# A change to a kernel

A Trainium2 kernel in raw Bass. Each change is traced through the code before it is run; then its result is given, and at the end why.

## The inputs

From the reference program:

~~~python
D_MODEL = 1024
BATCH = 1
SEQ = 1024
DEPTH = 1
D_MIX = D_MODEL
RWKV_HEADS = 8
RWKV_HEAD_DIM = 64
D_RWKV = RWKV_HEADS * RWKV_HEAD_DIM
DECAY_RANK = 64
ICLR_RANK = 64
GATE_RANK = 128
D_SHIFT = 3 * D_RWKV + DECAY_RANK + ICLR_RANK + GATE_RANK
S5_GROUP_CH = 16
D_S5 = D_MIX - D_RWKV
S5_GROUPS = D_S5 // S5_GROUP_CH
S5_STATE = 64
D_IN = D_SHIFT + D_S5
N_MEM = 256
XATTN_HEADS = 4
XATTN_HEAD_DIM = D_MODEL // XATTN_HEADS
N_EXPERT_GROUPS = 4
EXPERTS_PER_GROUP = 8
N_EXPERTS = N_EXPERT_GROUPS * EXPERTS_PER_GROUP
EXPERT_TOP_K = 2
D_EXPERT = 512
MOE_BLOCK = 128
RMS_EPS = 1e-6
GN_EPS = 64e-5
L2_EPS = 1e-12
kernel_name = "hybrid_rwkv7_s5_memxattn_hiermoe"
~~~

The reference program's inputs, by name, type and shape:

~~~text
x: float32 [1, 1024, 1024]
mem: float32 [1, 256, 1024]
norm_mix_w: float32 [1, 1024]
w_in: float32 [1, 1024, 2304]
mu_shift: float32 [1, 1792]
w0: float32 [1, 512]
w_decay_up: float32 [1, 64, 512]
a0: float32 [1, 512]
w_iclr_up: float32 [1, 64, 512]
w_gate_up: float32 [1, 128, 512]
k_k: float32 [1, 512]
k_a: float32 [1, 512]
r_k: float32 [1, 8, 64]
ln_x_w: float32 [1, 512]
ln_x_b: float32 [1, 512]
s5_lam_re: float32 [1, 32, 64]
s5_lam_im: float32 [1, 32, 64]
s5_log_dt: float32 [1, 32]
s5_b_re: float32 [1, 32, 64, 16]
s5_b_im: float32 [1, 32, 64, 16]
s5_c_re: float32 [1, 32, 16, 64]
s5_c_im: float32 [1, 32, 16, 64]
s5_d: float32 [1, 32, 16]
w_glu: float32 [1, 512, 512]
b_glu: float32 [1, 512]
w_mix_out: float32 [1, 1024, 1024]
norm_xattn_w: float32 [1, 1024]
norm_mem_w: float32 [1, 1024]
w_q: float32 [1, 1024, 1024]
w_k: float32 [1, 1024, 1024]
w_v: float32 [1, 1024, 1024]
w_o: float32 [1, 1024, 1024]
norm_moe_w: float32 [1, 1024]
w_router_group: float32 [1, 1024, 4]
b_router_group: float32 [1, 4]
w_router_expert: float32 [1, 4, 1024, 8]
b_router_expert: float32 [1, 4, 8]
w_exp_gate: float32 [1, 32, 1024, 512]
w_exp_up: float32 [1, 32, 1024, 512]
w_exp_down: float32 [1, 32, 512, 1024]
norm_final_w: float32 [1024]
~~~

## The kernel

This version passes the check below. Parts that the changes do not touch are left out, as marked.

~~~python
from contextlib import ExitStack
import concourse.bass as bass
import numpy as np
from concourse import mybir
F32 = mybir.dt.float32
I32 = mybir.dt.int32
U32 = mybir.dt.uint32
ALU = mybir.AluOpType
ACT = mybir.ActivationFunctionType
AX_X = mybir.AxisListType.X
ds = bass.ds
P = 128
D = 1024
T = 1024
KT = D // P
TT = T // P
HEADS, HD = 8, 64
J = HEADS * HD // P
CH = 64
NC = T // CH
# ... lines 21 to 41 left out
NROWS = _at
def program(nc, I, out, stop=99):
    ctx = ExitStack()
    with ctx:
        def sb(name, shape, dt=F32):
            return ctx.enter_context(nc.sbuf_tensor(name, shape, dt))
        sems = {}
        def sem(name):
            if name not in sems:
# ... lines 51 to 57 stand in the diff
            "pool_marks": ["consts_a", "consts_b", "reset_a", "reset_b", "bd_zero", "toe_zero", "router_consts"],
        }
        def once(event):
            return next((name, events.index(event) + 1) for name, events in ONCE.items() if event in events)
        def reach(event):
            return sem(once(event)[0]), 1
        def reached(event):
            return sem(once(event)[0]), once(event)[1]
        arena = sb("arena", [P, 50 * 1024])
        def unit(a, n=1):
            return arena[:, a * 1024:(a + n) * 1024]
        ident = sb("ident", [P, P])
# ... lines 70 to 73 left out
        lmask = sb("lmask", [P, 6, HD])
# ... lines 75 to 78 left out
        omka = sb("omka", [P, J])
        rkc = sb("rkc", [P, J, 2])
        small = sb("small", [P, 64])
        banks = [ctx.enter_context(nc.psum_tensor(f"bank{i}", [P, 512], F32)) for i in range(8)]
# ... lines 83 to 90 left out
        AR = unit(26, 8).rearrange("p (j c x) -> p j c x", j=J, c=NC)
        BK = unit(34, 8).rearrange("p (j c x) -> p j c x", j=J, c=NC)
# ... lines 93 to 99 left out
        SHIFTED = [12, 13] + [4 * kind + j for j in range(J) for kind in range(3)]
# ... lines 101 to 107 left out
        avecs = [unit(32 if j < J - 1 else 12) for j in range(J)]
        tmps = [unit(33 if j < J - 1 else 13) for j in range(J)]
        gcol = sb("gcol", [P, NC, J])
        wdi = unit(46)[:, 128:640]
        wgu = unit(42)[:, 0:512]
        resets = [unit(40 if j < J - 1 else 14) for j in range(J)]
        Vt = unit(4, 4).rearrange("p (i c) -> p i c", i=TT)
        Gt = unit(0, 4).rearrange("p (i c) -> p i c", i=TT)
        rks = sb("rks", [P, TT, HEADS])
        Yt = unit(16, 4).rearrange("p (i c) -> p i c", i=TT)
        def half(u, i):
            return unit(u + i // 2)[:, 512 * (i % 2):512 * (i % 2) + 512]
# ... lines 120 to 125 stand in the diff
        PM = [unit(8 + i).rearrange("p (h x) -> p h x", h=HEADS) for i in range(4)]
        TTbd = [jx(half(12, i)) for i in range(4)]
        LTbd = [jx(half(15, i)) for i in range(2)]
        Xbd = [jx(half(22, i)) for i in range(2)]
        TS = [half(23, i).rearrange("p (a j x) -> p a j x", a=2, j=J) for i in range(2)]
# ... lines 131 to 137 stand in the diff
                  (3, 0): (1, 0), (3, 1): (1, 1), (4, 0): (1, 2), (4, 1): (1, 3)}
        def pairs(eng, pair):
            pair(eng, -1, 1, True, False)
            with eng.Fori(0, 3) as i:
                pair(eng, i * 2, 0, True, True)
                pair(eng, i * 2 + 1, 1, True, True)
            pair(eng, 6, 0, True, True)
            pair(eng, 7, 1, False, True)
        gtmp = unit(42, 4)
# ... lines 147 to 257 left out
        def _(pool):
# ... lines 259 to 266 left out
            step(pool.memset(ident[:, :], 0.0))
            keep(ident[:, :], ALU.not_equal, 0, [[-1, P]], 1, 1.0)
# ... lines 269 to 274 left out
            pool.nop().then_inc(*reach("consts_a"))
# ... lines 276 to 280 left out
            step(pool.memset(lmask[:, :, :], 0.0))
            for h in (0, 64):
# ... lines 283 to 286 left out
                for lv in range(6):
                    m = 1 << lv
                    v = lmask[h:h + 64, lv, :].rearrange("p (b x) -> p b x", x=2 * m)
# ... lines 290 to 292 left out
            pool.nop().then_inc(*reach("consts_b"))
            pool.wait_ge(sem("w1_evac"), 8)
            pool.dma_start(d_w1, unit(26, 4)).then_inc(sem("s5_stored"), 16)
            pool.wait_ge(*reached("w2_ready"))
            pool.dma_start(d_w2, w2all).then_inc(sem("s5_stored"), 16)
            pool.wait_ge(*reached("trig_ready"))
            pool.dma_start(d_trig, unit(38, 4)).then_inc(sem("s5_stored"), 16)
            pool.wait_ge(*reached("kk_ready"))
# ... lines 301 to 303 left out
            for event, unit_ in (("reset_a", resets[0]), ("reset_b", resets[J - 1])):
                if event == "reset_a":
                    pool.wait_ge(sem("s5_stored"), 64)
                else:
                    pool.wait_ge(sem("elem_done"), J - 1)
                step(pool.memset(unit_, 1.0))
                step(pool.memset(unit_.rearrange("p (c x) -> p c x", x=CH)[:, :, 0:1], 0.0))
                pool.sem_inc(*reach(event))
# ... lines 312 to 318 stand in the diff
            pool.wait_ge(*reached("states_done"))
            step(pool.memset(Toe, 0.0))
            pool.sem_inc(*reach("toe_zero"))
            pool.wait_ge(sem("x_attn"), 4 + 2 * TT)
            for v, pat, base in ((io32, [[1, NE]], 0), (io4b, [[1, NG]], 8), (io8b, [[1, EPG]], 16), (io128, [[P, NE]], 0),
                                 (ioM, [[P, 7]], P), (ioO, [[1, OVER]], 0)):
                step(pool.iota(v, pat, base=base, channel_multiplier=0, allow_small_or_imprecise_dtypes=True))
            step(pool.iota(tokid, [[P, TT]], base=0, channel_multiplier=1))
            step(pool.memset(zint, 0))
            pool.sem_inc(*reach("router_consts"))
# ... lines 329 to 337 left out
            def gather_block(s, n, ns, lead):
                idx_loaded, xb_loaded = (sem("idx_loaded0"), sem("xb_loaded0")) if s == 0 else (sem("idx_loaded1"), sem("xb_loaded1"))
                pool.wait_ge(sem("xT_ps"), n * 2 + 2 * lead)
                pool.dma_start(idx[s], d_slot[ds(n * P, P), :]).then_inc(idx_loaded, 16)
# ... lines 342 to 362 left out
        def _(sp):
# ... lines 364 to 366 left out
            for name, (a, k) in ROWS.items():
                src = I[name][0]
                if name == "r_k":
                    src = src.rearrange("(j h) c -> j (h c)", j=J)
# ... lines 371 to 381 left out
            sp.dma_start(d_y[NE * P:SLOTS, :].rearrange("(b p) d -> p b d", p=P),
                         zeros.rearrange("p (o d) -> p o d", o=1).to_broadcast((P, OVER, D))).then_inc(sem("y_zeroed"), 16)
            sp.dma_start(wdi[0:64, :], I["w_decay_up"][0]).then_inc(sem("lora_loaded"), 16)
            sp.dma_start(wdi[64:128, :], I["w_iclr_up"][0]).then_inc(sem("lora_loaded"), 16)
            def load_tile(pos, s, column):
                sp.wait_ge(sem("z_done"), pos * 2 + 2)
                sp.dma_start(wring[s], w_in[:, :, ds(column, P)]).then_inc(sem("win_loaded0") if s == 0 else sem("win_loaded1"), 16)
# ... lines 389 to 393 left out
            with sp.Fori(0, J // 2) as jj:
# ... lines 395 to 398 left out
            sp.wait_ge(*reached("bd_zero"))
            sp.wait_ge(sem("tokens_evac"), 2 * TT)
            def stage(p, par):
                for h in range(2):
                    c = p * 2 + h
                    loaded = sem("ops_loaded0") if h == 0 else sem("ops_loaded1")
                    sp.wait_ge(sem("bkt_ps"), c + 1)
                    sp.wait_ge(sem("y_ps"), c + 1)
# ... lines 407 to 412 stand in the diff
                    loaded = sem("uv_loaded0") if h == 0 else sem("uv_loaded1")
                    sp.wait_ge(sem("y_ps"), p * 2 + (h + 3))
                    for v in (UV, V0):
                        sp.dma_start(v[h][64:128, :, :], Vt[64 * h:64 * h + 64, ds(p, 1), :].rearrange("p o (h v) -> p (o h) v", h=HEADS)
                                     ).then_inc(loaded, 16)
            def stage_pair(sp, p, par, prep, state):
                if prep:
                    stage(p + 1, 1 - par)
# ... lines 421 to 428 stand in the diff
            for a in range(TAU):
                sp.dma_start(Xg[GC * a:GC * a + GC, :, :], d_u[:, a, :].rearrange("(g i) c -> i g c", i=GC)).then_inc(sem("xg_loaded"), 16)
            sp.dma_start(w2all, d_w2).then_inc(sem("w2_loaded"), 16)
            sp.wait_ge(sem("Y_ready"), 2 + NC)
            sp.dma_start(unit(42, 4), d_trig).then_inc(sem("trig_loaded"), 16)
            sp.wait_ge(*reached("toe_zero"))
            for a in range(TAU):
                sp.dma_start(Toe[GC * a:GC * a + GC, :, GC * a:P], d_kk.rearrange("p (g x) -> p g x", g=GROUPS)[:, :, 0:P - GC * a]).then_inc(sem("toe_loaded"), 16)
            sp.dma_start(lnwb[:, 0:512], I["ln_x_w"].to_broadcast((P, 512))).then_inc(sem("ln_loaded"), 16)
            sp.dma_start(lnwb[:, 512:1024], I["ln_x_b"].to_broadcast((P, 512))).then_inc(sem("ln_loaded"), 16)
# ... lines 439 to 456 left out
            with sp.Fori(0, TT // 2) as ii:
                for s in range(2):
                    sp.wait_ge(sem("mix_ps"), ii * 4 + (2 * s + 2))
                    sp.dma_start(tokring[s], ymixT[:, :, ds(ii * 256 + s * 128, P)]).then_inc(sem("tok0_loaded") if s == 0 else sem("tok1_loaded"), 16)
# ... lines 461 to 465 left out
            with sp.Fori(0, KT // 2) as mm:
                for s in range(2):
                    sp.wait_ge(sem("k_ps"), mm * 2 + (s + 1))
                    sp.dma_start(wkr[s], wk[:, :, ds(mm * 256 + s * P, P)]).then_inc(sem("wk_loaded0") if s == 0 else sem("wk_loaded1"), 16)
            sp.wait_ge(sem("v_ps"), 4)
            sp.dma_start(wvo, I["w_o"][0].rearrange("(k p) n -> p k n", p=P)).then_inc(sem("wo_loaded"), 16)
            def load_expert(s, e, n, lead):
# ... lines 473 to 475 left out
                sp.dma_start(WG[s], I["w_exp_gate"][0, ds(e, 1)].rearrange("o (p k) n -> p (o k) n", p=P)).then_inc(g, 16)
                if lead:
                    sp.wait_ge(sem("up_ps"), n + lead)
                sp.dma_start(WU[s], I["w_exp_up"][0, ds(e, 1)].rearrange("o (p k) n -> p (o k) n", p=P)).then_inc(u, 16)
                if lead:
                    sp.wait_ge(sem("dn_ps"), n * 2 + 2 * lead)
                sp.dma_start(WD[s], I["w_exp_down"][0, ds(e, 1)].rearrange("o (p k) n -> p (o k) n", p=P)).then_inc(d, 16)
# ... lines 483 to 488 left out
            sp.dma_start(brt[:, 0:NG], I["b_router_group"].to_broadcast((P, NG))).then_inc(sem("router_loaded"), 16)
            sp.dma_start(brt[:, NG:NG + NE], I["b_router_expert"].rearrange("a g e -> a (g e)").to_broadcast((P, NE))).then_inc(sem("router_loaded"), 16)
# ... lines 491 to 500 left out
            with sp.Fori(0, OVER) as o:
                with sp.If(o < n_over):
                    e = sp.value_load(eid_i[0:1, ds(o, 1)], min_val=0, max_val=NE - 1)
# ... lines 504 to 506 left out
            sp.dma_start(wfin, I["norm_final_w"].rearrange("(o d) -> o d", o=1).to_broadcast((P, D))).then_inc(sem("wfin_loaded"), 16)
# ... lines 508 to 512 left out
        def norm_pe(pe, base, tiles):
            with pe.Fori(0, tiles // 2) as i:
                for s in range(2):
                    pe.wait_ge(sem("xs_ready"), i * 2 + (base + s + 1))
                    for q in range(2):
                        pe.wait_ge(sem("hT_ready"), i * 4 + (2 * base + 2 * s + q + 1))
                        for k in range(4):
                            t = pe.transpose(banks[4 + 2 * s + q][:, k * P:(k + 1) * P], xs[s][:, 4 * q + k, :], ident[:, :])
                        t.then_inc(sem("xsT_ps"), 1)
        @block.tensor
        def _(pe):
# ... lines 524 to 526 left out
            pe.transpose(banks[7][:, 0:NROWS], prow[0:NROWS, :], ident[0:NROWS, 0:NROWS]).then_inc(*reach("pcol_ps"))
            norm_pe(pe, 0, TT)
            pe.wait_ge(sem("hT_ready"), 4 + 2 * TT)
            pe.wait_ge(*reached("ldrow_ready"))
            pe.transpose(banks[4][:, 0:16], ldrow, ident[0:16, 0:16]).then_inc(*reach("dt_ps"))
            pe.wait_ge(sem("s5_loaded"), 96)
            for a in range(2):
                for r in range(4):
                    m = pe.transpose(banks[5 + a][0:64, r * P:(r + 1) * P], Craw[a][:, r, :], ident[:, :])
            m.then_inc(*reach("c_ps"))
# ... lines 537 to 548 left out
            pe.wait_ge(*reached("v1_ready"))
            for a in range(2):
                for q4 in range(4):
# ... lines 552 to 554 left out
                    for x in range(4):
                        m = pe.transpose(banks[4 + n % 2][:, x * P:(x + 1) * P], V1[a][:, 4 * q4 + x, :], ident[:, :])
# ... lines 557 to 559 left out
            pe.wait_ge(*reached("w2_ready"))
            for q4 in range(4):
                for h in range(2):
# ... lines 563 to 565 left out
                    for x in range(4):
                        q = 4 * q4 + x
                        o = banks[6 + h][0:16, x * P:(x + 1) * P]
                        r = slice(64 * h, 64 * h + 64)
# ... lines 570 to 575 left out
            for j in range(J):
# ... lines 577 to 597 left out
            for i in range(TT):
# ... lines 599 to 601 left out
                for j in range(J):
                    pe.transpose(banks[b][:, j * P:(j + 1) * P], PT[:, 8 + j, i * P:(i + 1) * P], ident[:, :])
                pe.matmul(banks[b + 1][:, :], PT[:, 13, i * P:(i + 1) * P], wgu[:, :], start=True, stop=True).then_inc(sem("tok_ps"), 1)
            pe.wait_ge(sem("elem_done"), J)
            pe.wait_ge(*reached("rkc_ready"))
            pe.wait_ge(sem("kk_norm"), 2 * J)
            for i in range(TT):
                for j in range(J):
                    m = pe.matmul(banks[4][:, 8 * i + 2 * j:8 * i + 2 * j + 2], PT[:, j, i * P:(i + 1) * P], rkc[:, j, :], start=True, stop=True)
            m.then_inc(*reach("rks_ps"))
            pe.wait_ge(sem("tokens_evac"), 2 * TT)
# ... lines 613 to 618 stand in the diff
                c, q = p * 2 + h, 2 * par + h
# ... lines 620 to 668 stand in the diff
                if prep:
                    for h in range(2):
                        prepare_pe(n, np_, h, not state)
                for lv in range(1, 6):
                    for gap in range(2):
                        for h in range(2 if prep else 0):
                            if gap == 0:
                                pe.wait_ge(sem("TS_ready"), n * 12 + (2 * lv - 1 + h))
                                for j in range(J):
                                    m = pe.matmul(LB[h][:, j * 64:j * 64 + 64], LTbd[h][:, j, :], TS[h][:, 0, j, :], start=True, stop=True)
# ... lines 679 to 685 stand in the diff
                                    m = pe.matmul(banks[3 + h][:, 256 + j * 64:256 + j * 64 + 64], Xbd[h][:, j, :], TS[h][:, 1, j, :], start=True, stop=True)
                                m.then_inc(sem("D_ps"), 1)
                        if state and (lv, gap) in PIECES:
                            state_pe(p, par, *PIECES[lv, gap])
            pairs(pe, pair_pe)
            pe.wait_ge(sem("xg_loaded"), 16 * TAU)
            pe.wait_ge(sem("w1_loaded"), 16)
            for q4 in range(4):
                for a in range(2):
# ... lines 695 to 707 left out
            for q4 in range(4):
                for h in range(2):
# ... lines 710 to 712 left out
                    for x in range(4):
                        q = 4 * q4 + x
                        o = banks[n % 4][:, x * P:(x + 1) * P]
                        r = slice(64 * h, 64 * h + 64)
# ... lines 717 to 733 left out
            for i in range(TT):
                if i >= 2:
                    pe.wait_ge(sem("ymix_rwkv"), i - 1)
                for j in range(J):
                    m = pe.transpose(banks[4 + i % 2][:, j * P:(j + 1) * P], Yt[:, i, j * P:(j + 1) * P], ident[:, :])
# ... lines 739 to 774 left out
            def queries(t):
                for m in range(KT):
                    if m % 4 == 0:
                        pe.wait_ge(sem("qr_ready"), t * 2 + (m // 4 + 1))
                    for k in range(KT):
                        mm = pe.matmul(banks[m // 4][:, (m % 4) * P:(m % 4 + 1) * P], wq[:, k, m * P:(m + 1) * P], hB[:, k, ds(t * P, P)],
# ... lines 781 to 783 left out
            def attend(t, s, last):
# ... lines 785 to 795 left out
                for i in range(2):
                    for h in range(XH):
                        m = pe.transpose(banks[4 + i][:, h * P:(h + 1) * P], pr_[:, h, i * P:(i + 1) * P], ident[:, :])
# ... lines 799 to 826 left out
            m.then_inc(*reach("logits_ps"))
            pe.wait_ge(*reached("marks_ready"))
            pe.wait_ge(*reached("consts_b"))
            pe.matmul(banks[1][:, 0:256], strictU[:, :], MS.rearrange("p i e -> p (i e)"), start=True, stop=False)
            pe.matmul(banks[1][:, 0:256], ones[:, :], MA.rearrange("p i e -> p (i e)"), start=False, stop=True)
            pe.matmul(banks[1][:, 256:288], ones[:, :], c32[0], start=True, stop=True).then_inc(*reach("ranks_ps"))
# ... lines 833 to 836 left out
            def tokens_pe(s, n, ns):
                pe.wait_ge(sem("xb_loaded0") if s == 0 else sem("xb_loaded1"), ns * 16 + 16)
                for q in range(2):
                    pe.wait_ge(sem("xbT_ready"), n * 2 + (q + 1))
                    for k in range(4):
                        m = pe.transpose(banks[q][:, k * P:(k + 1) * P], xb[s][:, 4 * q + k:D:KT], ident[:, :])
# ... lines 843 to 856 left out
            def hidden_pe(n):
                pe.wait_ge(sem("hid_ready"), n + 2)
                pe.wait_ge(sem("hidT_ready"), n + 1)
                for k in range(4):
                    m = pe.transpose(banks[4][:, k * P:(k + 1) * P], hid[:, k:FE:4], ident[:, :])
# ... lines 862 to 892 left out
        def norm_act(act, src, junk, base, tiles, use, stored=False, halves=None):
            with act.Fori(0, tiles) as i:
                if halves is not None:
                    act.wait_ge(halves, i * 2 + 6)
                act.activation(junk, src[:, ds(i, 1), :].rearrange("p o d -> p (o d)"), ACT.Square, accum_out=ss[:, ds(i, 1)]).then_inc(sem("ss_ready"), 1)
# ... lines 898 to 901 left out
            with act.Fori(0, tiles // 2) as i:
                for s in range(2):
# ... lines 904 to 906 left out
                    act.activation(xs[s], src[:, ds(i * 2 + s, 1), :].rearrange("p o (k d) -> p (o k) d", k=KT),
                                   ACT.Copy, scale=rstd[:, ds(i * 2 + s, 1)]).then_inc(sem("xs_ready"), 1)
        @block.scalar
        def _(act):
            act.wait_ge(*reached("pcol_ps"))
            act.activation(pcol[:, :], banks[7][:, 0:NROWS], ACT.Copy).then_inc(*reach("pcol_ready"))
# ... lines 913 to 916 left out
            act.activation(a5["dt"], banks[4][:, 0:16], ACT.Exp).then_inc(*reach("s5_dt"))
            act.wait_ge(*reached("s5_angle"))
# ... lines 919 to 921 left out
            act.activation(a5["cs"], a5["ra"], ACT.Sin).then_inc(*reach("s5_trig"))
            act.wait_ge(*reached("c_ps"))
            act.wait_ge(sem("s5_loaded"), 96)
            for a in range(2):
                for h in range(2):
                    for r in range(4):
                        act.activation(Cst[a][64 * h:64 * h + 64, 4 * r:4 * r + 4, :],
                                       banks[5 + a][0:64, r * P:(r + 1) * P].rearrange("n (q h o) -> n h q o", h=2, o=GC)[:, h, :, :],
                                       ACT.Copy).then_inc(sem("c_evac"), 1)
            act.sem_inc(sem("z_evac"), 4)
            def u_act(j):
                for h in range(2):
                    act.wait_ge(sem("z_done"), 4 + 2 * j + h + 1)
                    act.activation(uT[:, j, :].rearrange("p (a c) -> p a c", a=TAU)[:, :, 64 * h:64 * h + 64],
                                   banks[2 * (j % 2) + h][:, :].rearrange("p (c a) -> p a c", a=TAU), ACT.Copy).then_inc(sem("z_evac"), 1)
            def tile_act(pos):
                s = pos % 2
                act.wait_ge(sem("pt_ready"), pos - 4 + 1)
                for h in range(2):
                    act.wait_ge(sem("z_done"), 4 + 2 * pos + h + 1)
                    act.activation(zbuf[s][:, 1 + 512 * h:513 + 512 * h], banks[2 * s + h][:, :], ACT.Copy).then_inc(sem("z_evac"), 1)
            for j in range(4):
                u_act(j)
            for n in range(8):
                act.wait_ge(sem("w1_ps"), n + 1)
                act.activation(W1[n // 4][:, 4 * (n % 4):4 * (n % 4) + 4, :].rearrange("p q x -> p (q x)"), banks[4 + n % 2][:, :], ACT.Copy).then_inc(sem("w1_evac"), 1)
            tile_act(4)
            tile_act(5)
            for n in range(8):
                act.wait_ge(sem("kk_ps"), n + 1)
                q4, h = n // 2, n % 2
                act.activation(KK[:, 8 * q4 + h:8 * q4 + 8:2, :], banks[6 + h][0:16, :].rearrange("p (q x) -> p q x", q=4), ACT.Copy).then_inc(sem("kk_evac"), 1)
# ... lines 954 to 958 left out
            act.activation(small[:, 63:64], small[:, 8:9], ACT.Copy).then_inc(*reach("dwda_ready"))
            for j in range(J):
# ... lines 961 to 983 left out
                for h in range(2):
                    act.activation(tmp[:, 512 * h:512 * h + 512], banks[4 + h][:, :], ACT.Sqrt).then_inc(sem("kk_norm"), 1)
            for i in range(TT):
                b = 2 * (i % 2)
                act.wait_ge(sem("tok_ps"), i + 1)
                act.activation(Vt[:, i, :], banks[b][:, :], ACT.Copy).then_inc(sem("tokens_evac"), 1)
                act.activation(Gt[:, i, :], banks[b + 1][:, :], ACT.Copy).then_inc(sem("tokens_evac"), 1)
            act.wait_ge(*reached("rks_ps"))
# ... lines 992 to 997 stand in the diff
                a.then_inc(event, 1)
            def pair_act(act, p, par, prep, state):
                n, np_ = p + 1, 1 - par
                for h in range(2 if prep else 0):
                    q, c = 2 * np_ + h, n * 2 + h
                    act.wait_ge(sem("PM_ready"), c * 2 + 4)
                    diag(LTbd[h], lambda a: PM[q][0:64, a:HEADS:2, 0:64], sem("LTbd_ready"))
                    act.wait_ge(sem("bkt_ps"), c + 3)
                    act.activation(BKT[q].rearrange("p j x -> p (j x)"), banks[3 + h][:, :], ACT.Copy)
                    act.wait_ge(sem("TS_new"), n * 12 + (h + 1))
                    diag(TTbd[q], lambda a: TS[h][64 * a:64 * a + 64, 1, :, :], sem("TS_ready"))
                for lv in range(1, 6):
                    for gap in range(2):
                        for h in range(2 if prep else 0):
                            if gap == 0:
                                act.wait_ge(sem("Xst_ready"), n * 10 + (2 * lv - 1 + h))
                                diag(Xbd[h], lambda a: Xst[h][64 * a:64 * a + 64, :, :], sem("Xbd_ready"))
                            else:
                                act.wait_ge(sem("TS_new"), n * 12 + (2 * lv + 1 + h))
                                diag(TTbd[2 * np_ + h], lambda a: TS[h][64 * a:64 * a + 64, 1, :, :], sem("TS_ready"))
                        if state and (lv, gap) in PIECES:
                            h, piece = PIECES[lv, gap]
                            c = p * 2 + h
# ... lines 1021 to 1031 stand in the diff
                act.activation(E5[n % 2][:, 512 * (n // 2):512 * (n // 2) + 512], banks[n % 4][:, :], ACT.Copy).then_inc(sem("e_evac"), 1)
            for n in range(8):
                act.wait_ge(sem("y5_ps"), n + 1)
                q4, h = n // 2, n % 2
                act.activation(y5.rearrange("p (g c) -> p g c", g=GROUPS)[:, 8 * q4 + h:8 * q4 + 8:2, :],
                               banks[n % 4][:, :].rearrange("p (q c) -> p q c", q=4), ACT.Gelu_apprx_tanh).then_inc(sem("gelu_done"), 1)
                if n == 3:
                    act.wait_ge(*reached("gn_centred"))
                    act.activation(gtmp, unit(16, 4), ACT.Square).then_inc(*reach("gn_sq"))
            act.wait_ge(*reached("gn_var"))
            act.activation(gstat[:, 1, :], gstat[:, 1, :], ACT.Sqrt).then_inc(*reach("gn_std"))
# ... lines 1043 to 1047 left out
            for i in range(TT):
                act.wait_ge(sem("ymixT_ps"), i + 1)
                act.activation(ymixT[:, 0:4, i * P:(i + 1) * P], banks[4 + i % 2][:, :].rearrange("p (k t) -> p k t", k=4), ACT.Copy).then_inc(sem("ymix_rwkv"), 1)
# ... lines 1051 to 1055 left out
            with act.Fori(0, KT // 2) as mm:
                for s in range(2):
                    act.wait_ge(sem("k_ps"), mm * 2 + (s + 3))
                    act.activation(kT[:, ds(mm * 2 + s, 1), :].rearrange("p o m -> p (o m)"), banks[s][:, 0:MEM], ACT.Copy).then_inc(sem("kT_ready"), 1)
            def queries_act(t, s):
                for h in range(2):
                    act.wait_ge(sem("q_ps"), t * 2 + (h + 1))
                    act.activation(qr[s][:, 4 * h:4 * h + 4, :].rearrange("p k t -> p (k t)"), banks[h][:, :], ACT.Copy).then_inc(sem("qr_ready"), 1)
            def attend_act(t, s, last):
# ... lines 1065 to 1071 left out
                for i in range(2):
                    act.activation(pT[:, i, :, :].rearrange("p h t -> p (h t)"), banks[4 + i][:, :], ACT.Copy).then_inc(sem("pT_ready"), 1)
                act.wait_ge(sem("o_ps"), t + 1)
                for h in range(2):
                    act.activation(oR[s][:, 4 * h:4 * h + 4, :].rearrange("p k t -> p (k t)"), banks[6 + h][:, :], ACT.Copy).then_inc(sem("o_ready"), 1)
# ... lines 1077 to 1085 left out
            act.activation(e8[0][:, :, 0:NG], e8[0][:, :, 0:NG], ACT.Exp).then_inc(*reach("exp_l1"))
            act.wait_ge(*reached("dv_ready"))
            act.activation(s8[6], s8[6], ACT.Exp).then_inc(*reach("exp_dv"))
# ... lines 1089 to 1098 left out
            def hidden_act(n):
                act.wait_ge(sem("hidT_ps"), n + 2)
                act.wait_ge(sem("dn_ps"), n * 2 + 4)
                act.activation(hidT.rearrange("p k t -> p (k t)"), banks[4][:, :], ACT.Copy).then_inc(sem("hidT_ready"), 1)
            def down_act(s, n, ns):
# ... lines 1104 to 1106 left out
                act.activation(ysb[s][:, 0:512], banks[5][:, :], ACT.Copy).then_inc(sem("y_evac0"), 1)
                act.wait_ge(sem("y_evac0"), n + 2)
                act.wait_ge(sem("y_evac1"), n + 2)
                act.dma_start(d_y[ds(n * P, P), :], ysb[s]).then_inc(stored, 16)
# ... lines 1111 to 1124 left out
            with act.Fori(0, TT) as i:
                act.wait_ge(sem("y_added"), i * 2 + 2)
                act.activation(unit(16), Xr[:, ds(i, 1), :].rearrange("p o d -> p (o d)"), ACT.Square, accum_out=ss[:, ds(i, 1)]).then_inc(sem("ss_ready"), 1)
# ... lines 1128 to 1130 left out
        def norm_dve(dve, wname, dst, base, tiles, use):
# ... lines 1132 to 1136 left out
            with dve.Fori(0, tiles // 2) as i:
                for s in range(2):
                    for q in range(2):
# ... lines 1140 to 1142 left out
                        dve.tensor_tensor(dst[:, 4 * q:4 * q + 4, ds(i * 256 + s * 128, P)],
                                          banks[4 + 2 * s + q][:, :].rearrange("p (k t) -> p k t", k=4),
                                          gain[:, 4 * q:4 * q + 4, :].to_broadcast((P, 4, P)), ALU.mult).then_inc(sem("hT_ready"), 1)
        @block.vector
        def _(dve):
# ... lines 1148 to 1169 left out
            m.then_inc(*reach("rkc_ready"))
            dve.wait_ge(sem("s5_loaded"), 96)
            dve.tensor_copy(ldrow.rearrange("p (h n) -> p h n", h=2), ldt.rearrange("p (h o) -> p h o", o=1).to_broadcast((16, 2, NS))).then_inc(*reach("ldrow_ready"))
# ... lines 1173 to 1191 left out
            dve.tensor_scalar(A["ra"], A["ra"], float(np.pi / 2), None, ALU.add).then_inc(*reach("s5_angle"))
# ... lines 1193 to 1214 left out
            q_ = lambda v, n: v.rearrange("p (q o) -> p q o", o=1).to_broadcast((P, PAIRS, n))
# ... lines 1216 to 1225 left out
            def kq(v, k0, n, rev=False):
                return v[:, k0:k0 + n, :].rearrange("p k (q o) -> p q k o", o=1).to_broadcast((P, PAIRS, n, GC))
            def qx(v, n):
                return v.rearrange("p q (o x) -> p q o x", o=1).to_broadcast((P, PAIRS, n, GC))
            w4 = lambda v: v.rearrange("p q (k x) -> p q k x", x=GC)
            sc = s5_tmp[:, 0:2304].rearrange("p (q k x) -> p q k x", q=PAIRS, k=9)
            for a in range(2):
# ... lines 1233 to 1237 left out
                else:
                    dve.scalar_tensor_tensor(W2[1].rearrange("p q x -> p (q x)"), W2[1].rearrange("p q x -> p (q x)"), -1.0,
                                             sc.rearrange("p q k x -> p (q k x)"), ALU.mult, ALU.subtract).then_inc(*reach("w2_ready"))
# ... lines 1241 to 1252 left out
            m.then_inc(*reach("v1_ready"))
# ... lines 1254 to 1263 left out
            while n < SC:
                b = [v.rearrange("p (q o) -> p q o", o=1).to_broadcast((P, PAIRS, n)) for v in (A[p1[0]], A[p1[1]])]
# ... lines 1266 to 1270 left out
            dve.sem_inc(*reach("trig_ready"))
            dve.wait_ge(sem("kk_evac"), 8)
            d3 = s5_tmp[0:16, 0:512].rearrange("p (g x) -> p g x", g=GROUPS)
            tt(d3, ident[0:16, 0:16].rearrange("p (o x) -> p o x", o=1).to_broadcast((16, GROUPS, GC)),
               s5d.rearrange("p (g o) -> p g o", o=1).to_broadcast((16, GROUPS, GC)), ALU.mult)
            dve.tensor_tensor(KK[:, :, 0:GC], KK[:, :, 0:GC], d3, ALU.add).then_inc(*reach("kk_ready"))
# ... lines 1277 to 1284 left out
            dve.wait_ge(*reached("consts_b"))
# ... lines 1286 to 1290 left out
            for j in range(J):
# ... lines 1292 to 1298 left out
                dve.wait_ge(*reached("reset_a" if j < J - 1 else "reset_b"))
# ... lines 1300 to 1313 left out
                dve.wait_ge(sem("gexp_ready"), 3 * j + 3)
                dve.drain()
                dve.scalar_tensor_tensor(AR[:, j, :, 0:64], ch(kk), -1.0, ch(gprev), ALU.mult, ALU.mult)
                dve.tensor_tensor(AR[:, j, :, 64:128], ch(r), ch(gexp), ALU.mult)
                dve.tensor_tensor(avec, avec, kk, ALU.mult)
                dve.tensor_tensor(BK[:, j, :, 64:128], ch(k), ch(ginv), ALU.mult)
                dve.drain()
                dve.tensor_tensor(BK[:, j, :, 0:64], ch(avec), ch(ginv), ALU.mult)
# ... lines 1322 to 1329 stand in the diff
            def prepare_dve(n, par, h, first):
                c, q = n * 2 + h, 2 * par + h
                dve.wait_ge(sem("y_ps"), c + 1)
                for x in range(2):
                    dve.wait_ge(sem("pm_ps"), c * 2 + (x + 1))
                    dve.tensor_tensor(PM[q][:, 4 * x:4 * x + 4, :], banks[x][:, :].rearrange("p (h x) -> p h x", h=4),
                                      heads(pmask[:, :], 4), ALU.mult).then_inc(sem("PM_ready"), 1)
# ... lines 1337 to 1343 stand in the diff
                dve.drain()
                v = TS[h].rearrange("p a j x -> p (a j) x")
                dve.tensor_tensor(v, v, heads(eye[:, :], 2 * J), ALU.add).then_inc(sem("TS_new"), 1)
            def pair_dve(dve, p, par, prep, state):
                n, np_ = p + 1, 1 - par
                if prep:
                    for h in range(2):
                        prepare_dve(n, np_, h, not state)
                for lv in range(1, 6):
                    for gap in range(2):
                        if gap == 1:
                            dve.drain()
                        for h in range(2 if prep else 0):
                            if gap == 0:
                                dve.wait_ge(sem("X_ps"), n * 10 + (2 * lv - 1 + h))
# ... lines 1359 to 1384 stand in the diff
            dve.wait_ge(sem("xg_loaded"), 16 * TAU)
            dve.tensor_copy(Rtab.rearrange("p (q c) -> p q c", q=PAIRS), q_(A["r8"], SC))
            dve.drain()
            dve.memset(Rtab.rearrange("p (q c) -> p q c", q=PAIRS)[:, :, 0:1], 0.0)
            dve.wait_ge(sem("e_evac"), 8)
            dve.wait_ge(sem("trig_loaded"), 16)
            z4 = [zst[0], zst[1], rot[0], rot[1]]
            cmul((E5[0], E5[1]), (trig[0], trig[1]), (E5[0], E5[1]), z4, conj=True)
# ... lines 1393 to 1397 left out
            for o, c in enumerate((ALU.subtract, ALU.add)):
# ... lines 1399 to 1403 left out
                if o == 1:
                    m.then_inc(*reach("sprev_ready"))
# ... lines 1406 to 1408 left out
            bc = lambda v: v.rearrange("p (g o) -> p g o", o=1).to_broadcast((P, TT * HEADS, HD))
            dve.wait_ge(sem("Y_ready"), 2 + NC)
# ... lines 1411 to 1413 left out
            dve.tensor_tensor(Y3, Y3, bc(gstat[:, 0, :]), ALU.subtract).then_inc(*reach("gn_centred"))
# ... lines 1415 to 1420 left out
            dve.tensor_scalar(gstat[:, 1, :], gstat[:, 1, :], 1.0 / HD, 64e-5, ALU.mult, ALU.add).then_inc(*reach("gn_var"))
# ... lines 1422 to 1425 left out
            ln = lambda a: lnwb[:, 512 * a:512 * a + 512].rearrange("p (o c) -> p o c", o=1).to_broadcast((P, TT, 512))
# ... lines 1427 to 1430 left out
            dve.tensor_tensor(Yt, Yt, Gt, ALU.mult).then_inc(*reach("gn_done"))
# ... lines 1432 to 1442 left out
            with dve.Fori(0, TT // 2) as ii:
                for s in range(2):
                    for h in range(2):
                        dve.wait_ge(sem("mix_ps"), ii * 4 + (4 + 2 * s + h + 1))
                        v = Xr[:, ds(ii * 2 + s, 1), 512 * h:512 * h + 512].rearrange("p o d -> p (o d)")
# ... lines 1448 to 1457 left out
            def attend_dve(t, s):
# ... lines 1459 to 1466 left out
                dve.tensor_tensor(pr_, pr_, ssum[s].rearrange("p (h o) -> p h o", o=1).to_broadcast((P, XH, MEM)), ALU.mult).then_inc(sem("p_ready"), 1)
                for h in range(2):
                    dve.wait_ge(sem("oproj_ps"), t * 2 + (h + 1))
                    v = Xr[:, ds(t, 1), 512 * h:512 * h + 512].rearrange("p o d -> p (o d)")
# ... lines 1471 to 1479 left out
            b3 = lambda v, n: v.rearrange("p (o e) -> p o e", o=1).to_broadcast((P, TT, n))
            c3 = lambda v, n: v.rearrange("p (i o) -> p i o", o=1).to_broadcast((P, TT, n))
# ... lines 1482 to 1495 left out
            dve.tensor_tensor(e8[0][:, :, 0:NG], l1, c3(m1, NG), ALU.subtract).then_inc(*reach("l1_ready"))
            tt(e8[1][:, :, 0:NG], b3(io32[:, 0:NG], NG), c3(grp, NG), ALU.is_equal)
            tt(l2.rearrange("p i (g e) -> p i g e", g=NG), LG[:, :, NG:36].rearrange("p i (g e) -> p i g e", g=NG),
               e8[1][:, :, 0:NG].rearrange("p i (g o) -> p i g o", o=1).to_broadcast((P, TT, NG, EPG)), ALU.mult)
# ... lines 1500 to 1505 left out
            dve.tensor_tensor(s8[6], v1, v0, ALU.subtract).then_inc(*reach("dv_ready"))
# ... lines 1507 to 1523 left out
            dve.tensor_tensor(c32[0], MA[:, TT - 1, :], MS[:, TT - 1, :], ALU.add).then_inc(*reach("marks_ready"))
            dve.wait_ge(*reached("ranks_ps"))
            tt(cmpb, banks[1][:, 256:288].rearrange("p (e o) -> p e o", o=1).to_broadcast((P, NE, 7)),
               ioM.rearrange("p (o m) -> p o m", o=1).to_broadcast((P, NE, 7)), ALU.is_gt)
# ... lines 1528 to 1542 left out
            tt(cmpo, c32[2].rearrange("p (o e) -> p o e", o=1).to_broadcast((P, OVER, NE)),
               ioO.rearrange("p (b o) -> p b o", o=1).to_broadcast((P, OVER, NE)), ALU.is_le)
# ... lines 1545 to 1549 left out
            dve.tensor_copy(eid_i[:, 0:1], eid_i[:, 0:1]).then_inc(*reach("slots_ready"))
# ... lines 1551 to 1555 left out
            def tokens_dve(s, n, lead):
                dve.wait_ge(sem("up_ps"), n + lead)
                for q in range(2):
                    dve.wait_ge(sem("xT_ps"), n * 2 + (4 + q + 1))
                    dve.tensor_tensor(xbT[s][:, 4 * q:4 * q + 4, :], banks[q][:, :].rearrange("p (k t) -> p k t", k=4),
                                      gp[:, 4 * q:4 * q + 4, :].to_broadcast((P, 4, P)), ALU.mult).then_inc(sem("xbT_ready"), 1)
# ... lines 1562 to 1612 left out
~~~

## The check

Each version is built for the chip and then run in the instruction-level simulator with its race detector on. The run must end, and the outputs must be finite and agree with the reference within bounds. A version can fail by a data race, a semaphore race, a deadlock, NaN or inf, wrong values, a read of memory that it has not written, or a refusal by the build. The simulator fills memory that was never written with NaN and refuses most reads of bytes that still belong to an earlier tile. The race detector takes semaphore waits and drains, with what follows from them, as order. Queue order serves between TensorE's matmuls and transposes, except in the row-tile case below; on another engine it does not order a compute instruction's write after an earlier compute instruction's read, whatever the distance. It also counts as data races, when nothing orders them, two engines on one PSUM bank and 32-partition quadrant, reads included; two matmuls from different row tiles of one tiling mode into one bank and quadrant; and two Pool instructions in which different Q7 cores both read or both write the same 16 partitions, the cores being counted from each operand's start partition. A wait on an engine's compute instruction covers its earlier compute instructions. Most reads of SBUF or PSUM bytes last written under another tensor's name are refused, padding included.

## Change 1, to the kernel above

~~~diff
--- before.py
+++ after.py
@@ -51,7 +51,7 @@
                 sems[name] = ctx.enter_context(nc.semaphore(name))
             return sems[name]
         ONCE = {
-            "dve_marks": ["rkc_ready", "ldrow_ready", "s5_angle", "w2_ready", "v1_ready", "trig_ready", "kk_ready", "states_done",
+            "dve_marks": ["rkc_ready", "ldrow_ready", "s5_angle", "w2_ready", "v1_ready", "trig_ready", "kk_ready", "bd_zero2", "states_done",
                           "sprev_ready", "gn_centred", "gn_var", "gn_done", "l1_ready", "dv_ready", "marks_ready", "slots_ready"],
             "act_marks": ["pcol_ready", "s5_dt", "s5_trig", "dwda_ready", "rks_ready", "gn_sq", "gn_std", "exp_l1", "exp_dv"],
             "pe_marks": ["pcol_ps", "dt_ps", "c_ps", "rks_ps", "logits_ps", "ranks_ps"],
@@ -120,6 +120,7 @@
         jx = lambda v: v.rearrange("p (j x) -> p j x", j=J)
         ARc = [jx(half(42, i)) for i in range(4)]
         BKz = [unit(44 + s).rearrange("p (h x) -> p h x", h=HEADS) for s in range(2)]
+        BKc = [jx(half(20, i)) for i in range(2)]
         BKT = [jx(half(46, i)) for i in range(4)]
         UV = [half(48, i).rearrange("p (h v) -> p h v", h=HEADS) for i in range(2)]
         V0 = [half(49, i).rearrange("p (h v) -> p h v", h=HEADS) for i in range(2)]
@@ -131,7 +132,6 @@
         Xst = [jx(unit(24)[:, 256 * i:256 * i + 256]) for i in range(2)]
         Qst = jx(unit(24)[:, 512:768])
         Zbd = jx(unit(14)[:, 0:512])
-        Zst = jx(unit(14)[:, 512:768])
         Ztmp = jx(unit(14)[:, 768:1024])
         LB = [banks[2], banks[6]]
         PIECES = {(1, 0): (0, 0), (1, 1): (0, 1), (2, 0): (0, 2), (2, 1): (0, 3),
@@ -312,7 +312,7 @@
             pool.wait_ge(sem("pt_ready"), 2 + 14)
             step(pool.memset(unit(44, 2), 0.0))
             pool.wait_ge(sem("elem_done"), J)
-            for v in (unit(12, 2), unit(14)[:, 0:768], unit(15), unit(22), unit(49)[0:64, :]):
+            for v in (unit(14)[:, 0:512], unit(49)[0:64, :]):
                 step(pool.memset(v, 0.0))
             pool.sem_inc(*reach("bd_zero"))
             pool.wait_ge(sem("Y_ready"), 2 + NC)
@@ -407,6 +407,7 @@
                     for q in range(2):
                         sp.dma_start(BKz[h][64 * q:64 * q + 64, q:HEADS:2, :],
                                      BK[64 * q:64 * q + 64, :, ds(c, 1), :].rearrange("p j o x -> p j (o x)")).then_inc(loaded, 16)
+                    sp.dma_start(BKc[h], BK[:, :, ds(c, 1), :].rearrange("p j o x -> p j (o x)")).then_inc(loaded, 16)
                     sp.dma_start(ARc[2 * par + h], AR[:, :, ds(c, 1), :].rearrange("p j o x -> p j (o x)")).then_inc(loaded, 16)
             def stage_values(p):
                 for h in range(2):
@@ -421,8 +422,8 @@
                 if state:
                     stage_values(p)
             pairs(sp, stage_pair)
-            sp.wait_ge(sem("ops_loaded0"), 48 * (NC // 2))
-            sp.wait_ge(sem("ops_loaded1"), 48 * (NC // 2))
+            sp.wait_ge(sem("ops_loaded0"), 64 * (NC // 2))
+            sp.wait_ge(sem("ops_loaded1"), 64 * (NC // 2))
             sp.wait_ge(sem("s5_stored"), 64)
             sp.wait_ge(sem("u_stored"), 16)
             sp.dma_start(unit(26, 4), d_w1).then_inc(sem("w1_loaded"), 16)
@@ -613,6 +614,7 @@
             pe.wait_ge(*reached("rks_ready"))
             pe.wait_ge(*reached("consts_b"))
             pe.wait_ge(*reached("bd_zero"))
+            pe.wait_ge(*reached("bd_zero2"))
             pe.sem_inc(sem("bkt_ps"), 2)
             pe.sem_inc(sem("y_ps"), 4)
             def state_pe(p, par, h, piece):
@@ -620,49 +622,47 @@
                 if piece == 0:
                     pe.wait_ge(sem("Z_ready"), c + 1)
                     pe.wait_ge(sem("uv_loaded0") if h == 0 else sem("uv_loaded1"), p * 32 + 32)
+                    pe.wait_ge(sem("Y_ready"), c + 2)
+                    for j in range(J):
+                        pe.matmul(banks[7][:, j * P:(j + 1) * P], ARc[q][:, j, :], Zbd[:, j, :], start=(j == 0), stop=False, skip_group_check=True)
                     for x in range(HEADS):
-                        o = banks[5][64 * (x % 2):64 * (x % 2) + 64, (x // 2) * 64:(x // 2) * 64 + 64]
-                        pe.matmul(o, ARc[q][:, x // 2, 0:64], Zbd[:, x // 2, 64 * (x % 2):64 * (x % 2) + 64], start=True, stop=False)
-                        m = pe.matmul(o, PM[q][:, x, 0:64], V0[h][:, x, :], start=False, stop=True)
+                        m = pe.matmul(banks[7][0:64, x * 64:x * 64 + 64], PM[q][:, x, 0:64], V0[h][:, x, :], start=False, stop=(x == HEADS - 1),
+                                      skip_group_check=True)
                     m.then_inc(sem("Q_ps"), 1)
-                    pe.wait_ge(sem("Y_ready"), c + 1)
-                    for j in range(J):
-                        pe.matmul(banks[7][64 * h:64 * h + 64, j * P:(j + 1) * P], ARc[q][:, j, 64:128], Zbd[:, j, :],
-                                  start=(j == 0), stop=False, skip_group_check=True)
                 elif piece == 1:
                     pe.wait_ge(sem("Q_ready"), c + 1)
                     pe.wait_ge(sem("TS_ready"), p * 12 + (11 + h))
                     for j in range(J):
-                        m = pe.matmul(banks[5][:, 256 + j * 64:256 + j * 64 + 64], TTbd[q][:, j, :], Qst[:, j, :], start=True, stop=True)
+                        m = pe.matmul(banks[5][:, j * 64:j * 64 + 64], TTbd[q][:, j, :], Qst[:, j, :], start=True, stop=True)
                     m.then_inc(sem("U_ps"), 1)
                 elif piece == 2:
                     pe.wait_ge(sem("U_ready"), c * 2 + 2)
-                    for x in range(HEADS):
-                        o = banks[5][64 * (x % 2):64 * (x % 2) + 64, (x // 2) * 64:(x // 2) * 64 + 64]
-                        m = pe.matmul(o, BKT[q][:, x // 2, 64 * (x % 2):64 * (x % 2) + 64], UV[h][:, x, :], start=True, stop=True)
+                    for j in range(J):
+                        m = pe.matmul(banks[5][:, j * P:(j + 1) * P], BKT[q][:, j, :], UV[h][:, 2 * j:2 * j + 2, :].rearrange("p h v -> p (h v)"),
+                                      start=True, stop=True)
                     m.then_inc(sem("M_ps"), 1)
                 else:
                     for x in range(HEADS):
-                        m = pe.matmul(banks[7][64 * h:64 * h + 64, x * 64:x * 64 + 64], PM[q][:, x, 64:128], UV[h][:, x, :],
+                        m = pe.matmul(banks[7][64:128, x * 64:x * 64 + 64], PM[q][:, x, 64:128], UV[h][:, x, :],
                                       start=False, stop=(x == HEADS - 1), skip_group_check=True)
                     m.then_inc(sem("y_ps"), 1)
             def prepare_pe(n, par, h, first):
                 c, q = n * 2 + h, 2 * par + h
-                pe.wait_ge(sem("ops_loaded0") if h == 0 else sem("ops_loaded1"), n * 48 + 48)
+                pe.wait_ge(sem("ops_loaded0") if h == 0 else sem("ops_loaded1"), n * 64 + 64)
                 for x in range(HEADS):
                     if x % 4 == 0:
                         pe.wait_ge(sem("PM_ready"), c * 2 + (x // 4 + 1))
                     m = pe.matmul(banks[x // 4][:, (x % 4) * P:(x % 4 + 1) * P], BKz[h][:, x, :], ARc[q][:, x // 2, :], start=True, stop=True)
                     if x % 4 == 3:
                         m.then_inc(sem("pm_ps"), 1)
-                for x in range(HEADS):
-                    o = LB[h][64 * (x % 2):64 * (x % 2) + 64, (x // 2) * 64:(x // 2) * 64 + 64]
-                    m = pe.matmul(o, ARc[q][:, x // 2, 0:64], BKz[h][:, x, 0:64], start=True, stop=True)
+                for j in range(J):
+                    m = pe.matmul(LB[h][0:64, j * P:(j + 1) * P].rearrange("p (x s) -> p x s", x=2), ARc[q][:, j, 0:64],
+                                  BKz[h][:, 2 * j:2 * j + 2, 0:64], start=True, stop=True)
                 m.then_inc(sem("L_ps"), 1)
                 if not first:
                     pe.wait_ge(sem("TS_ready"), n * 12 + (h - 1))
-                for x in range(HEADS):
-                    m = pe.matmul(banks[3 + h][:, x * 64:x * 64 + 64], BKz[h][:, x, :], ident[:, 64 * (x % 2):64 * (x % 2) + 64], start=True, stop=True)
+                for j in range(J):
+                    m = pe.transpose(banks[3 + h][:, j * P:(j + 1) * P], BKc[h][:, j, :], ident[:, :])
                 m.then_inc(sem("bkt_ps"), 1)
             def pair_pe(pe, p, par, prep, state):
                 n, np_ = p + 1, 1 - par
@@ -679,7 +679,7 @@
                                 m.then_inc(sem("X_ps"), 1)
                             else:
                                 pe.wait_ge(sem("Xst_ready"), n * 10 + (2 * lv - 1 + h))
-                                for j in range(J):
+                                for j in range(J if lv < 5 else 0):
                                     pe.matmul(banks[3 + h][:, j * 64:j * 64 + 64], TTbd[2 * np_ + h][:, j, :], Xst[h][:, j, :], start=True, stop=True)
                                 pe.wait_ge(sem("Xbd_ready"), n * 10 + (2 * lv - 1 + h))
                                 for j in range(J):
@@ -992,6 +992,7 @@
             act.activation(rks.rearrange("p i h -> p (i h)"), banks[4][:, 0:64], ACT.Copy).then_inc(*reach("rks_ready"))
             act.sem_inc(sem("Y_ready"), 2)
             act.wait_ge(*reached("bd_zero"))
+            act.wait_ge(*reached("bd_zero2"))
             def diag(dst, src, event=None):
                 for q in range(2):
                     a = act.activation(dst[64 * q:64 * q + 64, :, 64 * q:64 * q + 64], src(q), ACT.Copy)
@@ -1021,11 +1022,11 @@
                             if piece == 1:
                                 act.wait_ge(sem("U_ps"), c + 1)
                                 for q in range(2):
-                                    act.activation(UV[h][0:64, q:HEADS:2, :], jx(banks[5][64 * q:64 * q + 64, 256:512]), ACT.Copy).then_inc(sem("U_ready"), 1)
+                                    act.activation(UV[h][0:64, q:HEADS:2, :], jx(banks[5][64 * q:64 * q + 64, 0:256]), ACT.Copy).then_inc(sem("U_ready"), 1)
                             elif piece == 3:
                                 act.wait_ge(sem("y_ps"), c + 5)
                                 act.activation(Yt[64 * h:64 * h + 64, ds(p, 1), :].rearrange("p o c -> p (o c)"),
-                                               banks[7][64 * h:64 * h + 64, :], ACT.Copy).then_inc(sem("Y_ready"), 1)
+                                               banks[7][64:128, :], ACT.Copy).then_inc(sem("Y_ready"), 1)
             pairs(act, pair_act)
             for n in range(8):
                 act.wait_ge(sem("e_ps"), n + 1)
@@ -1322,8 +1323,11 @@
                 dve.tensor_tensor(r, r, k, ALU.mult)
                 dve.tensor_copy(gcol[:, :, j:j + 1], ch(gexp)[:, :, 63:64]).then_inc(sem("elem_done"), 1)
                 dve.drain()
+            for v in (unit(12, 2), unit(15), unit(22)):
+                m = dve.memset(v, 0.0)
+            m.then_inc(*reach("bd_zero2"))
             dve.wait_ge(*reached("bd_zero"))
-            dve.wait_ge(*reached("consts_b"))
+            dve.drain()
             dve.sem_inc(sem("Z_ready"), 1)
             heads = lambda m, n: m.rearrange("p (o x) -> p o x", o=1).to_broadcast((m.shape[0], n, m.shape[1]))
             dve.sem_inc(sem("PM_ready"), 2)
@@ -1337,7 +1341,8 @@
                 if not first:
                     dve.wait_ge(sem("TS_ready"), n * 12 + (h - 1))
                 dve.wait_ge(sem("L_ps"), c + 1)
-                dve.tensor_tensor(TS[h][:, 0, :, :], jx(LB[h][:, 0:256]), heads(lmask[:, 0, :], J), ALU.mult)
+                for x in range(2):
+                    dve.tensor_tensor(TS[h][64 * x:64 * x + 64, 0, :, :], jx(LB[h][0:64, :])[:, :, 64 * x:64 * x + 64], heads(lmask[0:64, 0, :], J), ALU.mult)
                 dve.drain()
                 for x in range(2):
                     dve.tensor_tensor(TS[h][64 * x:64 * x + 64, 1, :, :], PM[q][0:64, x:HEADS:2, 0:64], heads(lmask1T[0:64, :], J), ALU.mult)
@@ -1359,26 +1364,28 @@
                                 dve.tensor_tensor(Xst[h], jx(LB[h][:, 0:256]), heads(lmask[:, lv, :], J), ALU.mult).then_inc(sem("Xst_ready"), 1)
                             else:
                                 dve.wait_ge(sem("D_ps"), n * 10 + (2 * lv - 1 + h))
-                                v = TS[h].rearrange("p a j x -> p (a j x)")
-                                dve.tensor_tensor(v, v, banks[3 + h][:, :], ALU.add).then_inc(sem("TS_new"), 1)
+                                a = 0 if lv < 5 else 256
+                                v = TS[h].rearrange("p a j x -> p (a j x)")[:, a:512]
+                                dve.tensor_tensor(v, v, banks[3 + h][:, a:512], ALU.add).then_inc(sem("TS_new"), 1)
                         if state and (lv, gap) in PIECES:
                             h, piece = PIECES[lv, gap]
                             c = p * 2 + h
                             if piece == 0:
                                 dve.wait_ge(sem("Q_ps"), c + 1)
-                                dve.tensor_copy(Qst.rearrange("p j x -> p (j x)"), banks[5][:, 0:256]).then_inc(sem("Q_ready"), 1)
+                                for x in range(2):
+                                    m = dve.tensor_copy(Qst[64 * x:64 * x + 64, :, :], jx(banks[7][0:64, :])[:, :, 64 * x:64 * x + 64])
+                                m.then_inc(sem("Q_ready"), 1)
                             elif piece == 2:
                                 dve.drain()
                                 dve.wait_ge(sem("M_ps"), c + 1)
-                                dve.tensor_tensor(Ztmp, Zst, jx(banks[5][:, 0:256]), ALU.add)
+                                diagonal = [(slice(64 * x, 64 * x + 64), slice(64 * x, 64 * x + 64)) for x in range(2)]
+                                for r, x in diagonal:
+                                    dve.tensor_tensor(Ztmp[r, :, :], Zbd[r, :, x], jx(banks[5][r, :])[:, :, x], ALU.add)
                                 dve.drain()
-                                gc = gcol[:, ds(c, 1), :].rearrange("p o j -> p (o j)").rearrange("p (j o) -> p j o", o=1)
-                                for x in range(2):
-                                    r = slice(64 * x, 64 * x + 64)
-                                    gx = gcol[64 * x:64 * x + 64, ds(c, 1), :].rearrange("p o j -> p (o j)").rearrange("p (j o) -> p j o", o=1)
-                                    m = dve.tensor_tensor(Zbd[r, :, 64 * x:64 * x + 64], Ztmp[r, :, :], gx.to_broadcast((64, J, 64)), ALU.mult)
+                                for r, x in diagonal:
+                                    g = gcol[r, ds(c, 1), :].rearrange("p o j -> p (o j)").rearrange("p (j o) -> p j o", o=1)
+                                    m = dve.tensor_tensor(Zbd[r, :, x], Ztmp[r, :, :], g.to_broadcast((64, J, 64)), ALU.mult)
                                 m.then_inc(sem("Z_ready"), 1)
-                                dve.tensor_tensor(Zst, Ztmp, gc.to_broadcast((P, J, 64)), ALU.mult)
                 dve.drain()
             pairs(dve, pair_dve)
             dve.sem_inc(*reach("states_done"))
~~~

### Trace

1. The hunks in diff order:
- `dve_marks` gains "bd_zero2" between kk_ready and states_done.
- BKc is added: two halves of unit 20.
- Zst (unit 14, 512:768) is removed.
- Pool zeroes only unit 14 0:512 and unit 49 rows 0:64.
- SP adds one BKc load per chunk; the final ops_loaded waits become 64 * 8.
- PE and ACT wait for bd_zero2.
- PE state: Q and Y share bank 7, U moves to bank 5 0:256, M fills bank 5.
- PE prepare: L goes on rows 0:64 of LB, BKT comes by transpose of BKc, ops_loaded counts 64.
- PE level 5 omits the left half of D.
- ACT: new U and Y source slices.
- DVE zeroes units 12, 13, 15, 22; one consts_b wait becomes a drain.
- DVE: TS 0 is read from LB rows 0:64, the level 5 add is halved, Q is copied from bank 7, and Z is updated in Zbd.

2. Marks. The increments are kk_ready (7), bd_zero2 (8), states_done (9), all on DVE in that program order. `m.then_inc(*reach("bd_zero2"))` sits after the j loop and `dve.sem_inc(*reach("states_done"))` after the pairs. `reached` recomputes later indices, so the counts agree.

3. Does any old access to units 12, 13, 15, 22 collide with the DVE memsets? Pool used to do them after `elem_done` J, an increment made by DVE itself, so what other engines had finished was known through DVE. Pool's own stores and resets precede reset_a and reset_b, which DVE waits for. DVE's own earlier accesses are cut off by the `dve.drain()` that ends each j pass. PE's rks matmuls read `PT[:, 0..3]`; the base of PT is in left-out lines, and the old memset had no wait for them either. Nothing printed opens a gap here.

4. Who sees the zeros? TTbd, LTbd and Xbd are filled by ACT's `diag` and read by PE. Both wait for bd_zero2, and the wait on the last memset covers the earlier ones. Zbd (unit 14 0:512) and V0 rows 0:64 stay with Pool, under bd_zero, which PE, ACT, DVE and SP await. Ztmp is not zeroed, but step 9 shows it written before it is read. DVE's dropped consts_b wait is repeated earlier, at `dve.wait_ge(*reached("consts_b"))` before the j loop. The masks are still ordered.

5. BKc. Shape [128, 4, 128], 512 columns per slot; unit 20 holds both. No printed definition live in this phase names unit 20 (Yt is 16-19, Xbd 22, TS 23, Xst 24). The aliases in lines 83 to 107 are left out. SP writes only after bd_zero (hence elem_done 4) and tokens_evac 16, so token and elementwise work is past. After the pairs, SP's immediate reloads start at unit 26; later tenants cannot be checked fully. Reuse: the stage waits `bkt_ps` c+1. PE seeds 2, and chunk k's transpose brings k+3, so chunk c-2, the last reader of slot h, gives c+1. Chunk 2 waits for 3, chunk 15 for 16. This closes exactly.

6. Load counts. Each chunk makes two BKz, one BKc and one ARc DMA: 64. Slot h waits n*64+64: 64 at n=0, 256 at n=3, 512 at n=7, and the final wait is 512. The next load of the slot needs bkt_ps, which follows PE's wait for the full count, so two generations never fill one count together.

7. Bank 7. Piece 0 writes `ARc[q][:, j, :]` times Zbd on all 128 rows: A part on 0:64, R part on 64:128. j=0 starts and clears the bits of all four quadrants; j=1..3 find clear bits and overwrite. The PM matmuls then accumulate Q on rows 0:64, and piece 3 accumulates on 64:128, with no start between. Every matmul has K=128, so there are no separate row tiles. Is the old Y still being read? Y_ready is seeded 2, and piece 0 waits c+2: 2 at c=0, 3 at c=1, 17 at c=15, so chunk c-1 is evacuated. DVE's read of Q is closed by Q_ready in piece 1 before any further write. ACT reads rows 64:128 after `y_ps` c+5. For a deadlock, ACT's Y copy for h=0 stands at (2,1) and PE's next piece 0 at (3,0); h=1's copy at (4,1) precedes the next pair. No cycle.

8. Q, U, M layout. Head 2j+x sits in Q columns 128j+64x; the copy takes `[:, :, 64*x:64*x+64]` into Qst rows 64x. U fills bank 5 0:256 and ACT reads 0:256. M overwrites it only after U_ready 2c+2. The next U write follows Z_ready, attached after DVE's M reads. M column block j is 128 channels by two heads; its diagonal blocks are the ones read.

9. Z update. Z = (Zbd + M)*g on the diagonal blocks: the same recurrence as Zst, since Zbd began at zero. Both Ztmp row halves are written, a drain follows, then Zbd is written. PE's Zbd reads are finished by M_ps. The next chunk reads Zbd after another `dve.drain()`. Off-diagonal zeros are never touched. Each SBUF pair, Ztmp with gcol, shares start partition 64x.

10. L and BKT. `LB[h][0:64, j*P:(j+1)*P]` takes heads 2j and 2j+1 from padded BKz; the padding removes the other head. It uses all 512 columns, one bank. DVE reads [:, :, 64x:...] with `lmask[0:64]`; the passing code builds both mask halves in the same h loop. Is bank 2 or 6 still being read when L is written? DVE's last X read led to Xst_ready, which PE awaited at level 5. The level 1 X write waits for TS_ready, after DVE's L read. The transpose of BKc gives positions by paired channels, column 64(2j+x), the same as the former identity products. It is fp32 to an fp32 bank, legal for TensorE. ACT copies it before the diag that raises TS_ready, so D overwrites it afterwards.

11. Level 5. D's left half would update TS 0, whose next use is the new prepare, after an overwrite. DVE adds only 256:512, which PE writes with start. Does dropping the Xst matmuls lose an ordering? ACT's Xst read still leads through Xbd_ready and D_ps to DVE, before the next Xst write. The right half still feeds TTbd through TS_new and TS_ready.

12. Operand legality. PSUM reads with shifted output partitions start at 0 or 64. Each DVE operation has at most one PSUM tensor input. The Trainium skill's "PSUM — Partial Sum Buffer" page keys conflicts by bank and 32-row quadrant; the new Q reader (quadrants 0,1) and Y reader (2,3) do not meet.

13. Weighing. The riskiest new access is piece 0's full-height write of bank 7, closed by the wait `Y_ready` c+2 and by Q_ready. The remaining doubt is the unseen tenants of unit 20 and of the zeroed units. No printed line yields a fault; the forecast is a pass.

Verdict before the run: it passes the check (chance of passing: 88 in 100).

### Result

The version passed the check.

## Why change 1 passed

A near version failed with a data race:

~~~text
PsumBankConflict: PSUM bank conflict (core 0): PE WRITE(bank7) and the earlier Activation READ(bank7) both use PSUM bank 7, partitions 64-95, and nothing orders them: the earlier instruction is Activation instruction #230 and engine PE is only synchronized with Activation instructions through #229.
Prior Instruction I-4927 : ACT Activation out=[dt.float32@arena_set:R[Activation_tmp_4925][[51200, 64], [1, 512]]] in=[dt.float32@bank7_set+32768:[[512, 64], [1, 512]], 0, 1, 0] func=ActivationFunctionType.Copy  update:S[Y_ready]++1
[cut]
~~~

From that version to this one:

~~~diff
--- before.py
+++ after.py
@@ -623,5 +623,5 @@
                     pe.wait_ge(sem("Z_ready"), c + 1)
                     pe.wait_ge(sem("uv_loaded0") if h == 0 else sem("uv_loaded1"), p * 32 + 32)
-                    pe.wait_ge(sem("Y_ready"), c + 1)
+                    pe.wait_ge(sem("Y_ready"), c + 2)
                     for j in range(J):
                         pe.matmul(banks[7][:, j * P:(j + 1) * P], ARc[q][:, j, :], Zbd[:, j, :], start=(j == 0), stop=False, skip_group_check=True)
~~~

The riskiest access is piece 0's write of bank 7. `ARc[q][:, j, :]` now fills all 128 rows. Every chunk's Y is then built on rows 64:128, and ACT reads it from `banks[7][64:128, :]`. In the kernel before the change, Y went to rows `64 * h`, so consecutive chunks used different quadrants. There `Y_ready` c+1 was enough: the seed is 2, and c+1 proves the copy of chunk c-2, the last user of that half.

With one shared half, chunk c must follow the copy of chunk c-1. That copy brings `Y_ready` to c+2, which is what `pe.wait_ge(sem("Y_ready"), c + 2)` demands: 3 at c=1, 17 at c=15.

The near version kept c+1, so at c=1 the seed alone met the wait. Its message reports a PE write of bank 7 against an Activation `Copy` that reads 64 rows of bank 7 and updates `Y_ready`, conflicting on partitions 64-95, with PE synchronized only through #229 and not #230. The pair is likely one chunk's Y copy and the next chunk's piece 0; the message names no chunk. The rule that two engines need an order on one bank and quadrant comes from the check and the Trainium skill's PSUM page.

Q on rows 0:64 is kept safe by the `Q_ready` wait in piece 1.

The trace in hindsight. The forecast was right. Step 7 decided it: it asked whether the old Y is still being read, counted the seed of 2 and the waits 2, 3 and 17, and found that chunk c-1 is evacuated. Those numbers recount correctly, and the near version fails on exactly that access.

Step 3 (base of `PT`, other engines' last accesses to the zeroed units), step 5 (tenants of unit 20) and step 10 (how `lmask` is filled) rested partly on left-out lines. The pass settles for the simulator that no race or out-of-bounds value arises from them; it shows nothing about a chip.

To carry over. When a change makes alternating chunks share PSUM quadrants they used to split, recount the evacuation wait from its seed: it must now cover the previous chunk, not the one before it.
